# A change to a kernel

A Trainium2 kernel in raw Bass. Each change is traced through the code before it is run; then its result is given, and at the end why.

## The inputs

From the reference program:

~~~python
D_MODEL = 1024
BATCH = 1
SEQ = 512
DEPTH = 1
CHUNK = 64
D_MIX = D_MODEL
D_MLSTM = D_MIX // 2
N_MLSTM_HEADS = 4
DH_MLSTM = D_MLSTM // N_MLSTM_HEADS
CONV_W = 4
D_GMLP = D_MIX - D_MLSTM
N_GMLP_GROUPS = 8
DG_GMLP = D_GMLP // N_GMLP_GROUPS
GMLP_BLOCK = 128
D_IN = 4 * D_MLSTM + 2 * N_MLSTM_HEADS + 2 * D_GMLP
N_EXPERT_GROUPS = 4
EXPERTS_PER_GROUP = 8
N_EXPERTS = N_EXPERT_GROUPS * EXPERTS_PER_GROUP
TOP_K = 2
D_FF_EXPERT = 512
MOE_BLOCK = 128
EPS = 1e-6
DEPTH_2 = 2
N_MIXERS = 2
N_HGRN_LAYERS = (DEPTH_2 + 1) // 2
N_ATTN_LAYERS = DEPTH_2 // 2
HGRN_EXPAND = 128
HGRN_HEADS = D_MODEL // HGRN_EXPAND
HGRN_KEY_DIM = HGRN_EXPAND
HGRN_VAL_DIM = D_MODEL // HGRN_HEADS
HGRN_QK_WIDTH = HGRN_HEADS * HGRN_KEY_DIM
HGRN_V_WIDTH = HGRN_HEADS * HGRN_VAL_DIM
HGRN_IN_WIDTH = 2 * HGRN_QK_WIDTH + 2 * HGRN_V_WIDTH
HGRN_CHUNK = 64
ATTN_HEAD_DIM = 128
DILATED_GROUPS = ((128, 1), (512, 4), (2048, 16))
HEADS_PER_GROUP = 4
N_GROUPS = len(DILATED_GROUPS)
def setup_inputs(seed=0):
    out = dict(first_inputs(seed))
    for name, value in second_inputs(seed + 1).items():
        if name != "x":
            out[name + "_2"] = value
    return out
def setup_inputs(seed=0):
    import zlib
    import numpy as np
    out = dict(_drawn_inputs(seed))
    spreads = {}
    factors = {'b_igate': 64.0,
     'g_gmlp_v': 128.384,
     'b_spatial': 200.0,
     'b_router_group': 3.001,
     'b_router_expert': 3.042,
     'norm_mix_2': 3.174,
     'norm_ffn_2': 3.084,
     'hgrn_lb_logits_2': 2.816,
     'hgrn_out_norm_2': 4.092,
     'final_norm_2': 7.119}
    for name, (base, spread) in spreads.items():
        noise = np.random.default_rng([zlib.crc32(name.encode()), seed]).standard_normal(out[name].shape)
        drawn = base * np.exp(spread * noise) if base else spread * noise
        out[name] = __import__('jax').numpy.asarray(drawn.astype(out[name].dtype))
    for name, factor in factors.items():
        out[name] = (out[name] * factor).astype(out[name].dtype)
    return out
~~~

## The kernel

This version passes the check below. Parts that the changes do not touch are left out, as marked.

~~~python
from contextlib import ExitStack
import numpy as np
import concourse.bass as bass
from concourse import mybir
ALU = mybir.AluOpType
ACT = mybir.ActivationFunctionType
AX = mybir.AxisListType
F32 = mybir.dt.float32
F32R = mybir.dt.float32r
I32 = mybir.dt.int32
U32 = mybir.dt.uint32
P = 128
T = 512
TB = T // P
D = 1024
# ... lines 16 to 24 left out
HH = 8
# ... lines 26 to 56 left out
C_COLS, C_N = columns(("ident", P), ("upper", P), ("strict", P), ("ones", P), ("blocks64", P), ("negmask", P),
# ... lines 58 to 61 left out
P3_COLS, P3_N = columns(("n_mix", 2 * KC), ("n_ffn", 2 * KC), ("lb", 3 * KC), ("og", 1), ("fin", D),
# ... lines 63 to 65 left out
        self.sem, self.n, self.per_trip, self.trip, self.start = sem, 0, 0, None, 0
# ... lines 67 to 80 left out
def build(nc, x_in, weights_in, constants_in, phase1_in, phase2_in, phase3_in, out):
    with ExitStack() as ctx:
        def sem(name):
            return ctx.enter_context(nc.semaphore(name))
# ... lines 85 to 92 left out
        at_b = at_a + 24 * T * 4
# ... lines 94 to 96 left out
        def place(name, shape, at, dt=F32):
            return nc.alloc_sbuf_tensor_at(name, [P] + shape, dt, offset=at)
        KB2 = T * 4
# ... lines 100 to 105 left out
        def cols(tile, table, name):
            at, n = table[name]
            return tile[:, at:at + n]
        ident, ones = cols(con, C_COLS, "ident"), cols(con, C_COLS, "ones")
        eps = cols(con, C_COLS, "eps")
# ... lines 111 to 165 left out
        both, row, lift = tiny("both", [TB, NE]), tiny("row", [TB, NE]), tiny("lift", [TB, NE])
# ... lines 167 to 187 left out
        par3 = place("par3", [P3_N], at_par)
        sq = [place(f"sq{n}", [T], at_a2 + n * KB2) for n in range(2)]
        rms = place("rms", [T], at_a2 + 2 * KB2)
        u_tmp = place("u_tmp", [T], at_a2 + 3 * KB2)
        o_hi = place("o_hi", [HH, T], at_b, F32R)
        o_lo = place("o_lo", [HH, T], at_b + 8 * KB2, F32R)
        fx = place("fx", [2, T], at_b + 16 * KB2)
# ... lines 195 to 201 stand in the diff
        q_dec = [place(f"q_dec{n}", [T], at_a2 + (5 + 2 * n) * KB2) for n in range(2)]
        b_exp = place("b_exp", [2], at_x + 352)
        turn = place("turn", [8], at_x + 576)
        lbs = [place(f"lbs{n}", [KC], at_x + 384 + 32 * n) for n in range(6)]
# ... lines 206 to 217 left out
        at_stat = at_par + P3_COLS["levels"][0] * 4
# ... lines 219 to 231 left out
            width = (256, P, P)[g]
            at = h * 1024 if g == 0 else 4096 + (g - 1) * 2048 + h * 512
            return prob[:, at:at + TB * width].rearrange("p (b s) -> p b s", b=TB)
        def group_order(ap, g):
# ... lines 236 to 243 stand in the diff
        def query_part(pool, p, hh, n):
            w = 64 >> n
            pool.wait_ge(lev_exp, p * 14 + (7 * hh + n + 1))
            if n >= 2:
                pool.wait_ge(lev_ready, p * 16 + (8 * hh + n - 1))
            def view(ap):
                return ap.rearrange("p (n t) -> p n t", t=2 * w)[:, :, w:]
            nc.gpsimd.tensor_tensor(view(q_dec[n % 2][:]), view(fx[:, n % 2]), view(qry[:, hh]), ALU.mult).then_inc(q_ready, 1)
        bank = [ctx.enter_context(nc.psum_tensor(f"bank{n}", [P, T], F32)) for n in range(8)]
# ... lines 253 to 289 left out
        proj_ready, f_sig, f_ready, f_log, run_ready = (sem("proj_ready"), sem("f_sig"), sem("f_ready"), sem("f_log"),
                                                        sem("run_ready"))
        q_taken, v_taken, g_taken = sem("q_taken"), sem("v_taken"), sem("g_taken")
        set_up, gap_to_ref, lev_exp, k_ready, q_ready = (sem("set_up"), sem("gap_to_ref"), sem("lev_exp"),
# ... lines 294 to 301 stand in the diff
        order_stored, order_landed, share_arg, share_exp, share_ready = [
            sem(n) for n in ("order_stored", "order_landed", "share_arg", "share_exp", "share_ready")]
        p_ready, p_turned, pt_ready, ao_sum, ao_hi_ready, ao_lo_ready = [
            sem(n) for n in ("p_ready", "p_turned", "pt_ready", "ao_sum", "ao_hi_ready", "ao_lo_ready")]
# ... lines 306 to 309 left out
        def _(sp):
# ... lines 311 to 315 left out
            with sp.Fori(1, STREAM_END // RAW) as i:
                for j in range(RAW):
                    sp.wait_ge(lo_ready, i * RAW + (j + 1 - RAW))
                    sp.dma_start(raw[:, j], weights_in[bass.ds(i * RAW + j, 1)].rearrange("u p n -> p (u n)")) \
# ... lines 320 to 326 left out
        def _(pe):
# ... lines 328 to 395 left out
            for h in range(H1):
# ... lines 397 to 428 left out
                nc.tensor.matmul(bank[6][:], ones, ml_b[:], start=True, stop=True).then_inc(h_ss, 1)
# ... lines 430 to 551 left out
            def norm(k):
                at = norm_bank(k)
                for c in range(KC):
                    pe.wait_ge(n_sq, KC * k + c + 1)
                    nc.tensor.matmul(at[:], ones, sq[c % 2][:], start=c == 0, stop=c == KC - 1).then_inc(n_sum, 1)
# ... lines 557 to 571 left out
            norm(0)
            normed(0)
            pe.wait_ge(set_up, 5)
            with pe.Fori(0, HH // 2) as p:
# ... lines 576 to 581 stand in the diff
                        pe.wait_ge(q_taken, p * 2 + 2)
                    for half in range(2):
                        out_bank = bank[(2 * j + half) % 4]
                        if j == 2:
                            for b in range(2):
                                tokens = slice((2 * half + b) * P, (2 * half + b) * P + P)
                                mm = token_chunk(out_bank[:, b * 256:b * 256 + 256], j % 2, tokens)
# ... lines 589 to 594 stand in the diff
                            pe.wait_ge(k_ready, p * 14 + (7 * hh + n + 1))
                            pe.wait_ge(q_ready, p * 14 + (7 * hh + n + 1))
                        if n >= 2:
                            pe.wait_ge(lev_taken, p * 16 + (8 * hh + n - 1))
                        for b in range(TB):
                            t = slice(b * P, b * P + P)
# ... lines 601 to 623 stand in the diff
            def ffn(l, u0):
                norm(1 + 2 * l)
                normed(1 + 2 * l)
                def unit(n, done, i=None):
# ... lines 628 to 734 left out
        def _(act):
            steps = Count(act_step)
            def chain(instruction):
                act.wait_ge(act_step, steps.mark(instruction))
            def split(n):
# ... lines 740 to 742 left out
                nc.scalar.activation(w_hi[:, n % 2], raw[:, n % RAW], ACT.Copy).then_inc(hi_ready, 1)
            act.wait_ge(x_landed, 16)
            for b in range(TB):
                if b:
                    act.wait_ge(sq_ready, b)
                nc.scalar.activation(junk[:], res[:, b], ACT.Square, accum_out=small[:, 0, b:b + 1]).then_inc(sq_ready, 1)
            act.wait_ge(rms_arg, 1)
            nc.scalar.activation(small[:, 2], small[:, 1], ACT.Sqrt).then_inc(root_ready, 1)
# ... lines 751 to 754 left out
            for c in range(KC):
                act.wait_ge(turned, c + 1)
                nc.scalar.activation(u_hi[:, c], bank[c % 4][:], ACT.Copy,
                                     scale=cols(par1, P1_COLS, "n1g")[:, c:c + 1]).then_inc(u_hi_ready, 1)
            for n in range(N_IN):
                split(n + 1)
                for half in range(2):
                    q = 2 * n + half
                    ready = (in_ready, n + 1) if half == 0 else (unit_used, n + 1)
                    if q < 8:
                        act.wait_ge(in_conv, q + 1)
                        nc.scalar.activation(qk[:, q], qk[:, q], ACT.Silu).then_inc(qk_ready, 1)
# ... lines 767 to 779 left out
                if n == 1:
                    act.wait_ge(soft_arg, 1)
                    chain(nc.scalar.activation(r_e[0:H1, :], r_e[0:H1, :], ACT.Exp))
                    nc.scalar.activation(r_e[0:H1, :], r_e[0:H1, :], ACT.Ln, bias=1.0).then_inc(soft_log, 1)
                if n == 3:
                    act.wait_ge(rows_ready, 1)
                    nc.scalar.activation(e_neg_m[0:H1, :], e_neg_m[0:H1, :], ACT.Exp, scale=-1.0).then_inc(em_ready, 1)
# ... lines 787 to 793 left out
                if n == 7:
                    act.wait_ge(rms_arg, 2)
                    nc.scalar.activation(small[:, 6], small[:, 5], ACT.Sqrt).then_inc(root_ready, 1)
            for h in range(H1):
# ... lines 798 to 802 left out
                nc.scalar.activation(gm_b[:], gm_a[:], ACT.Square).then_inc(gated_sq, 1)
# ... lines 804 to 806 left out
                nc.scalar.activation(gm_b[:], bank[7][:], ACT.Sqrt, scale=1.0 / 64, bias=eps).then_inc(gated_root, 1)
                act.wait_ge(h_ready, h + 1)
                nc.scalar.activation(ml_b[:], ml_a[:], ACT.Square).then_inc(h_sq, 1)
                act.wait_ge(yg_ready, h + 1)
                nc.scalar.activation(u_hi[:, 4 + h], gm_a[:], ACT.Copy).then_inc(yg_hi, 1)
                act.wait_ge(h_ss, h + 1)
                nc.scalar.activation(ml_b[:], bank[6][:], ACT.Sqrt, scale=1.0 / P, bias=eps).then_inc(h_root, 1)
                act.wait_ge(ym_ready, h + 1)
                nc.scalar.activation(u_hi[:, h], ml_a[:], ACT.Copy).then_inc(ym_hi, 1)
# ... lines 816 to 818 left out
            for b in range(TB):
# ... lines 820 to 822 left out
                nc.scalar.activation(y_rows[:, 0], res[:, b], ACT.Square, accum_out=rms2[:, 0, b:b + 1]).then_inc(sq_ready, 1)
            act.wait_ge(rms_arg, 3)
            nc.scalar.activation(rms2[:, 2], rms2[:, 1], ACT.Sqrt).then_inc(root_ready, 1)
# ... lines 826 to 828 left out
            for c in range(KC):
                act.wait_ge(turned, KC + c + 1)
                nc.scalar.activation(u_hi[:, c], bank[c % 4][:], ACT.Copy).then_inc(u_hi_ready, 1)
            act.wait_ge(router_arg, 1)
            nc.scalar.activation(gap[:], gap[:], ACT.Exp).then_inc(router_exp, 1)
            act.wait_ge(router_arg, 2)
            nc.scalar.activation(best[:, 5], best[:, 4], ACT.Exp).then_inc(router_exp, 1)
            def expert_tokens():
                nc.scalar.activation(xe_hi[:, 0:4], bank[0][:].rearrange("p (c t) -> p c t", c=4), ACT.Copy)
                nc.scalar.activation(xe_hi[:, 4:8], bank[1][:].rearrange("p (c t) -> p c t", c=4), ACT.Copy) \
                    .then_inc(xe_hi_ready, 1)
            def split_of(i, c):
                act.wait_ge(raw_landed[c % RAW], i * (16 * 2 * PER_EXPERT // RAW) + 16 * ((U_MOE + c) // RAW + 1))
                act.wait_ge(unit_used, i * (2 * PER_EXPERT) + (U_MOE + c - 3))
                nc.scalar.activation(hi_slot(c), raw[:, c % RAW], ACT.Copy).then_inc(hi_ready, 1)
            def expert_pair(i, last):
                for b in range(2):
# ... lines 846 to 848 left out
                    end = last and b == 1
                    split_of(i, c0 + 4)
                    act.wait_ge(unit_used, u0 + 2)
                    nc.scalar.activation(gate[:], bank[2][:], ACT.Silu).then_inc(silu_ready, 1)
                    split_of(i, c0 + 5)
                    if not end:
# ... lines 855 to 857 left out
                    nc.scalar.activation(hid_hi[:], bank[4][:].rearrange("p (c t) -> p c t", c=4), ACT.Copy)                         .then_inc(hid_hi_ready, 1)
                    act.wait_ge(xe_turned, e + 2)
                    expert_tokens()
                    if not end:
# ... lines 862 to 864 left out
                    nc.scalar.activation(y_rows[:, b, 0:512], bank[5][:], ACT.Copy)
                    nc.scalar.activation(y_rows[:, b, 512:1024], bank[6][:], ACT.Copy).then_inc(y_ready, 1)
                    if not end:
# ... lines 868 to 878 left out
            with act.If(overflowing(act)):
                with act.Fori(0, N_OVER) as v:
                    act.wait_ge(over_products, v * 4 + 1)
                    nc.scalar.activation(over_xe[:, 0:4], bank[0][:].rearrange("p (c t) -> p c t", c=4), ACT.Copy)
                    nc.scalar.activation(over_xe[:, 4:8], bank[1][:].rearrange("p (c t) -> p c t", c=4), ACT.Copy) \
                        .then_inc(over_copies, 1)
                    act.wait_ge(over_products, v * 4 + 2)
                    nc.scalar.activation(gate[:], bank[2][:], ACT.Silu).then_inc(over_copies, 1)
                    act.wait_ge(over_products, v * 4 + 3)
                    nc.scalar.activation(over_hidt[:], bank[4][:].rearrange("p (c t) -> p c t", c=4), ACT.Copy) \
                        .then_inc(over_copies, 1)
                    act.wait_ge(over_products, v * 4 + 4)
                    nc.scalar.activation(y_rows[:, 0, 0:512], bank[5][:], ACT.Copy)
                    nc.scalar.activation(y_rows[:, 0, 512:1024], bank[6][:], ACT.Copy).then_inc(over_copies, 1)
            for b in range(TB):
# ... lines 894 to 896 left out
                nc.scalar.activation(x_rows[:, 0], res[:, b], ACT.Square, accum_out=rms2[:, 4, b:b + 1]).then_inc(sq_ready, 1)
            act.wait_ge(rms_arg, 4)
            nc.scalar.activation(rms2[:, 6], rms2[:, 5], ACT.Sqrt).then_inc(root_ready, 1)
            def norm(k, wait_chunk):
                for c in range(KC):
# ... lines 902 to 904 left out
                    nc.scalar.activation(sq[c % 2][:], hs[:, c], ACT.Square).then_inc(n_sq, 1)
                act.wait_ge(n_sum, KC * k + KC)
                nc.scalar.activation(rms[:], norm_bank(k)[:], ACT.Sqrt, scale=1.0 / D, bias=eps).then_inc(n_root, 1)
                for c in range(KC):
                    act.wait_ge(u_ready, KC * k + c + 1)
                    nc.scalar.activation(u_hi[:, c], u_tmp[:], ACT.Copy).then_inc(u_hi_ready, 1)
            def split_trip(n, i, per):
                act.wait_ge(raw_landed[n % RAW], i * (16 * per // RAW) + 16 * (n // RAW + 1))
                act.wait_ge(unit_used, i * per + (n - 1))
                nc.scalar.activation(w_hi[:, n % 2], raw[:, n % RAW], ACT.Copy).then_inc(hi_ready, 1)
# ... lines 915 to 920 stand in the diff
                act.wait_ge(proj_ready, p * 4 + 1)
                nc.scalar.activation(fx[:, 0], bank[0][:], ACT.Sigmoid).then_inc(f_sig, 1)
                act.wait_ge(unit_used, p * 4 + (U_HG + 1))
                nc.scalar.activation(fx[:, 1], bank[1][:], ACT.Sigmoid).then_inc(f_sig, 1)
                split_trip(U_HG + 2, p, 4)
                for hh in range(2):
                    act.wait_ge(f_ready, p * 2 + (hh + 1))
                    nc.scalar.activation(fx[:, hh], fx[:, hh], ACT.Ln).then_inc(f_log, 1)
# ... lines 929 to 965 stand in the diff
                base = l * FC
                norm(1 + 2 * l, lambda c: act.wait_ge(h_added, 24 * l + c + 1))
                def unit(n, chunk, slot, i=None):
# ... lines 969 to 976 left out
                    nc.scalar.activation(f_gate[s][:], bank[2 * s][:], ACT.Silu).then_inc(f_silu, 1)
                    act.wait_ge(f_prod, at(chunk + 1))
                    dst = hid2_hi[:, slot] if i is None else hid2_hi[:, bass.ds(i * 4 + slot, 1)].rearrange("p c t -> p (c t)")
                    nc.scalar.activation(dst, f_hid[s][:], ACT.Copy).then_inc(f_hi, 1)
# ... lines 981 to 996 left out
            for g in range(3):
                for half in range(2):
# ... lines 999 to 1001 left out
                    for b in range(2):
                        nc.scalar.activation(vals[:, g, 2 * b:2 * b + 2, half * 256:half * 256 + 256],
                                             bank[b][:].rearrange("p (b c) -> p b c", b=2), ACT.Copy).then_inc(v_ready, 1)
                for pair in range(2):
                    for kind in range(2):
                        split(U_QKV + 6 * g + 2 + 2 * pair + kind + 1)
                    for half in range(2):
# ... lines 1009 to 1011 left out
                        nc.scalar.activation(pr, pr, ACT.Exp, scale=DH_SCALE).then_inc(sc_exp, 1)
            act.wait_ge(share_arg, 1)
            for g in range(3):
                last = nc.scalar.activation(share[:, g], share[:, g], ACT.Exp, scale=DH_SCALE)
            last.then_inc(share_exp, 1)
            for m in range(3 * AH):
# ... lines 1018 to 1021 left out
                last = nc.scalar.activation(flat[:, 0:T], bank[at][:], ACT.Copy)
                if g == 0:
                    last = nc.scalar.activation(flat[:, T:T + 384], bank[at + 1][:, 0:384], ACT.Copy)
                last.then_inc(pt_ready, 1)
                act.wait_ge(ao_sum, m + 1)
                nc.scalar.activation(natural_order(ao_hi[:, m], g), group_order(bank[at + 2][:], g), ACT.Copy) \
# ... lines 1028 to 1031 left out
            for b in range(TB):
                act.wait_ge(fin_turned, b + 1)
                for half in range(2):
                    if b or half:
                        act.wait_ge(sq_ready, 4 * TB + 2 * b + half)
                    nc.scalar.activation(out_sq[:], bank[2 * b + half][:], ACT.Square,
                                         accum_out=out_rms[:, half, b:b + 1]).then_inc(sq_ready, 1)
            act.wait_ge(rms_arg, 5)
            nc.scalar.activation(out_rms[:, 4], out_rms[:, 3], ACT.Sqrt).then_inc(root_ready, 1)
        @block.vector
        def _(dve):
            steps = Count(dve_step)
            def chain(instruction):
                dve.wait_ge(dve_step, steps.mark(instruction))
            def split(n):
                dve.wait_ge(hi_ready, n + 1)
                nc.vector.tensor_tensor(w_lo[:, n % 2], raw[:, n % RAW], w_hi[:, n % 2].bitcast(F32), ALU.subtract) \
# ... lines 1049 to 1056 left out
            nc.vector.tensor_tensor(wif_lo[:], cols(par1, P1_COLS, "w_if").rearrange("p (k c) -> p k c", k=KC),
                                    wif_hi[:].bitcast(F32), ALU.subtract).then_inc(narrow_lo, 1)
            split(0)
            for c in range(KC):
                dve.wait_ge(u_hi_ready, c + 1)
                nc.vector.scalar_tensor_tensor(u_lo[:, c], bank[c % 4][:], cols(par1, P1_COLS, "n1g")[:, c:c + 1],
                                               u_hi[:, c].bitcast(F32), ALU.mult, ALU.subtract).then_inc(u_lo_ready, 1)
# ... lines 1064 to 1083 left out
            for n in range(N_IN):
                split(n + 1)
                for half in range(2):
# ... lines 1087 to 1093 left out
                    for back in (1, 2, 3):
                        last = nc.vector.scalar_tensor_tensor(qk[:, q, back:], src[:, 0:T - back], tap[3 - back],
# ... lines 1096 to 1115 left out
            for h in range(H1):
# ... lines 1117 to 1128 left out
                bias = cols(par1, P1_COLS, "b_sp")[:, h * P:(h + 1) * P].unsqueeze(1).to_broadcast([P, TB, P])
# ... lines 1130 to 1135 left out
                for j in range(TB):
                    at = (bank[1][:], bank[2][:, 0:384], bank[3][:, 0:256], bank[3][:, 256:384])[j]
                    last = nc.vector.scalar_tensor_tensor(dec[:, j, j * P:], at, DH_SCALE, dec[:, j, j * P:],
# ... lines 1139 to 1179 left out
            nc.vector.tensor_tensor(wr_lo[:], cols(par2, P2_COLS, "w_r").rearrange("p (k c) -> p k c", k=KC),
                                    wr_hi[:].bitcast(F32), ALU.subtract).then_inc(narrow_lo, 1)
# ... lines 1182 to 1199 left out
            nc.vector.tensor_tensor(gap[:], logit[:, :, 0:EG], over_last(best[:, 0], EG), ALU.subtract).then_inc(router_arg, 1)
# ... lines 1201 to 1208 left out
            nc.vector.tensor_tensor(best[:, 4], best[:, 3], best[:, 2], ALU.subtract).then_inc(router_arg, 1)
# ... lines 1210 to 1251 left out
            def expert_tokens():
                nc.vector.tensor_tensor(xe_lo[:, 0:4], bank[0][:].rearrange("p (c t) -> p c t", c=4),
                                        xe_hi[:, 0:4].bitcast(F32), ALU.subtract)
                nc.vector.tensor_tensor(xe_lo[:, 4:8], bank[1][:].rearrange("p (c t) -> p c t", c=4),
                                        xe_hi[:, 4:8].bitcast(F32), ALU.subtract).then_inc(xe_lo_ready, 1)
            def split_of(i, c):
                dve.wait_ge(hi_ready, i * (2 * PER_EXPERT) + (U_MOE + c + 1))
                nc.vector.tensor_tensor(lo_slot(c), raw[:, c % RAW], hi_slot(c).bitcast(F32), ALU.subtract).then_inc(lo_ready, 1)
            def expert_pair(i, last):
                for b in range(2):
# ... lines 1262 to 1264 left out
                    end = last and b == 1
# ... lines 1266 to 1270 left out
                    if not end:
                        split_of(i, c0 + 6)
                    dve.wait_ge(hid_hi_ready, e + 1)
                    nc.vector.tensor_tensor(hid_lo[:], bank[4][:].rearrange("p (c t) -> p c t", c=4),
                                            hid_hi[:].bitcast(F32), ALU.subtract).then_inc(hid_lo_ready, 1)
                    if not end:
# ... lines 1277 to 1279 left out
                    if not end:
# ... lines 1281 to 1296 left out
            for k in range(2):
                for b in range(TB):
                    last = nc.vector.scalar_tensor_tensor(res[:, b], y_pairs[:, b, k], weight[:, k, b:b + 1], res[:, b],
# ... lines 1300 to 1308 left out
            chain(nc.vector.reciprocal(rms2[:, 7], rms2[:, 6]))
# ... lines 1310 to 1316 left out
            def norm(k, gains):
                dve.wait_ge(n_root, k + 1)
                chain(nc.vector.reciprocal(rms[:], rms[:]))
                for c in range(KC):
# ... lines 1321 to 1325 left out
                    nc.vector.tensor_tensor(u_lo[:, c], u_tmp[:], u_hi[:, c].bitcast(F32), ALU.subtract) \
                        .then_inc(u_lo_ready, 1)
            def split_trip(n, i, per):
                dve.wait_ge(hi_ready, i * per + (n + 1))
                nc.vector.tensor_tensor(w_lo[:, n % 2], raw[:, n % RAW], w_hi[:, n % 2].bitcast(F32), ALU.subtract) \
# ... lines 1331 to 1342 left out
            g_mix, g_ffn = cols(par3, P3_COLS, "n_mix"), cols(par3, P3_COLS, "n_ffn")
# ... lines 1344 to 1346 left out
            nc.vector.tensor_tensor(lb_view, lb_view, lbs[0][:].unsqueeze(1).to_broadcast([P, 3, KC]), ALU.subtract) \
# ... lines 1348 to 1352 left out
            chain(nc.vector.reciprocal(lbs[2][:], lbs[1][:]))
            low, span = lbs[3], lbs[4]
            chain(nc.vector.tensor_tensor(low[:], lb_view[:, 0], lbs[2][:], ALU.mult))
# ... lines 1356 to 1361 stand in the diff
                for hh in range(2):
                    h = bass.ds(p * 2 + hh, 1)
                    dve.wait_ge(f_sig, p * 2 + (hh + 1))
                    chain(nc.vector.tensor_scalar(fx[:, hh], fx[:, hh], span[:, h], low[:, h], ALU.mult, ALU.add))
                    nc.vector.tensor_scalar(key[:, hh], fx[:, hh], -1.0, 1.0, ALU.mult, ALU.add).then_inc(f_ready, 1)
                split_trip(U_HG + 2, p, 4)
# ... lines 1368 to 1374 stand in the diff
                        if n < 7:
                            w = 64 >> n
                            dve.wait_ge(lev_exp, p * 14 + (7 * hh + n + 1))
# ... lines 1378 to 1412 stand in the diff
                base = l * FC
                norm(1 + 2 * l, g_ffn[:, l * KC:l * KC + KC])
                def unit(n, chunk, slot, i=None):
# ... lines 1416 to 1425 left out
                    c = slice(slot, slot + 1) if i is None else bass.ds(i * 4 + slot, 1)
                    nc.vector.tensor_tensor(hid2_lo[:, c].rearrange("p c t -> p (c t)"), f_hid[s][:],
                                            hid2_hi[:, c].bitcast(F32).rearrange("p c t -> p (c t)"), ALU.subtract) \
# ... lines 1429 to 1442 left out
            cos, sin = cols(par3, P3_COLS, "cos"), cols(par3, P3_COLS, "sin")
            band = cols(par3, P3_COLS, "band")
# ... lines 1445 to 1490 left out
            for g in range(3):
                last = nc.vector.tensor_tensor(share[:, g], nat[g][:, :, 0:AH], top[:], ALU.subtract)
# ... lines 1493 to 1498 left out
            chain(nc.vector.reciprocal(den[:], den[:]))
            for g in range(3):
                nc.vector.tensor_tensor(share[:, g], share[:, g], den[:], ALU.mult).then_inc(share_ready, 1)
            for m in range(3 * AH):
# ... lines 1503 to 1505 left out
                nc.vector.tensor_tensor(natural_order(ao_lo[:, m], g), group_order(bank[at + 2][:], g),
                                        natural_order(ao_hi[:, m].bitcast(F32), g), ALU.subtract).then_inc(ao_lo_ready, 1)
# ... lines 1508 to 1513 left out
            chain(nc.vector.reciprocal(out_rms[:, 5], out_rms[:, 4]))
            for b in range(TB):
                if b >= 2:
                    dve.wait_ge(out_stored[b % 2], 16)
                for half in range(2):
                    c = slice(half * T, half * T + T)
                    last = nc.vector.scalar_tensor_tensor(out_tile[b % 2][:, c], bank[2 * b + half][:], out_rms[:, 5, b:b + 1],
                                                          cols(par3, P3_COLS, "fin")[:, c], ALU.mult, ALU.mult)
                last.then_inc(fin_ready, 1)
        @block.gpsimd
        def _(pool):
# ... lines 1525 to 1536 left out
            for b in range(TB):
                for k in range(2):
                    nc.gpsimd.indirect_dma_start(
                        out=slot_table, out_offset=bass.IndirectOffsetOnAxis(ap=dest[:, k, b:b + 1], axis=0),
# ... lines 1541 to 1548 left out
            def gather(e):
                nc.gpsimd.indirect_dma_start(
                    out=x_rows[:, e % 2], out_offset=None, in_=token_rows,
                    in_offset=bass.IndirectOffsetOnAxis(ap=slots[:, e, 0:1], axis=0),
# ... lines 1553 to 1555 left out
            for e in range(NE):
                pool.wait_ge(y_ready, e + 1)
                nc.gpsimd.indirect_dma_start(
                    out=pair_rows, out_offset=bass.IndirectOffsetOnAxis(ap=slots[:, e, 1:2], axis=0),
# ... lines 1560 to 1566 left out
            with pool.If(overflowing(pool)):
                for v in range(N_OVER):
                    at_unit = pool.value_load(over_int[0:1, v:v + 1]) * PER_EXPERT + U_MOE
                    pool.dma_start(over_weights[:], weights_in[bass.ds(at_unit, 4)].rearrange("u p n -> p u n"))                         .then_inc(over_w, 16)
                    nc.gpsimd.indirect_dma_start(
                        out=x_rows[:, 0], out_offset=None, in_=token_rows,
                        in_offset=bass.IndirectOffsetOnAxis(ap=over_slots[:, v, 0:1], axis=0),
                        bounds_check=T - 1, oob_is_err=False).then_inc(over_x, 16)
                    pool.wait_ge(over_products, v * 4 + 2)
                    pool.dma_start(over_weights[:, 0:2], weights_in[bass.ds(at_unit + 4, 2)].rearrange("u p n -> p u n"))                         .then_inc(over_w, 16)
                    pool.wait_ge(over_copies, v * 4 + 4)
                    nc.gpsimd.indirect_dma_start(
                        out=pair_rows, out_offset=bass.IndirectOffsetOnAxis(ap=over_slots[:, v, 1:2], axis=0),
# ... lines 1580 to 1584 left out
            pool.dma_start(par3[:], phase3_in).then_inc(params_landed, 16)
            pool.wait_ge(u_lo_ready, 3 * KC)
            for tile in (k_dec[0], k_dec[1], q_dec[0], q_dec[1], ws):
                nc.gpsimd.memset(tile[:], 0.0).then_inc(set_up, 1)
            with pool.Fori(0, HH // 2) as p:
                for hh in range(2):
                    if hh == 0:
# ... lines 1592 to 1598 stand in the diff
                        x3 = fx[:, n % 2].rearrange("p (n t) -> p n t", t=2 * w)
                        ref = r3[:, :, w - 1:w].to_broadcast([P, T // (2 * w), w])
                        if n >= 2:
                            pool.wait_ge(k_ready, p * 14 + (7 * hh + n - 1))
                            pool.wait_ge(q_ready, p * 14 + (7 * hh + n - 1))
                        nc.gpsimd.tensor_tensor(x3[:, :, 0:w], ref, r3[:, :, 0:w], ALU.subtract)
                        nc.gpsimd.tensor_tensor(x3[:, :, w:], r3[:, :, w:], ref, ALU.subtract).then_inc(gap_to_ref, 1)
# ... lines 1606 to 1615 left out
            def sub_max(m):
# ... lines 1617 to 1619 left out
                nc.gpsimd.tensor_tensor(pr, pr, stat[g][:, :, h:h + 1].to_broadcast(list(pr.shape)), ALU.subtract) \
# ... lines 1621 to 1722 left out
def phase3(a):
# ... lines 1724 to 1731 left out
    key, query = t, s
# ... lines 1733 to 1756 left out
~~~

## The check

Each version is built for the chip and then run in the instruction-level simulator with its race detector on. The run must end, and the outputs must be finite and agree with the reference within bounds. A version can fail by a data race, a semaphore race, a deadlock, NaN or inf, wrong values, a read of memory that it has not written, or a refusal by the build. The simulator fills memory that was never written with NaN and refuses most reads of bytes that still belong to an earlier tile.

## Change 1, to the kernel above

~~~diff
--- before.py
+++ after.py
@@ -195,7 +195,10 @@
         key = place("key", [2, T], at_b + 18 * KB2)
         run = place("run", [2, T], at_b + 20 * KB2)
         qry = place("qry", [2, T], at_b + 22 * KB2)
-        sg = place("sg", [2, T], at_b + 24 * KB2)
+        far_q = place("far_q", [T], at_b + 24 * KB2)
+        far_k = place("far_k", [T], at_b + 25 * KB2)
+        o_raw = place("o_raw", [HH, T], at_b)
+        o_tmp = place("o_tmp", [HH, T], at_b + 8 * KB2)
         val = place("val", [TB, 256], at_b + 26 * KB2)
         ws = place("ws", [TB, T], at_a2)
         k_dec = [place(f"k_dec{n}", [T], at_a2 + (4 + 2 * n) * KB2) for n in range(2)]
@@ -236,8 +239,10 @@
             return ap.rearrange("q (r p) -> q p r", r=STEP[g])
         def natural_order(ap, g):
             return ap.rearrange("q (p r) -> q p r", r=STEP[g])
+        def head_of(tile, p, hh):
+            return tile[:, bass.ds(p * 2 + hh, 1)].rearrange("p h t -> p (h t)")
         lb_tile = cols(par3, P3_COLS, "lb")
-        HG_STEPS = 2 + 2 * 4
+        HG_STEPS = 2 + 2 * 2 + 2
         PROJ_ATTN = 4 * (HH // 2) + FC
         def norm_bank(k):
             return bank[0 if k else 7]
@@ -294,8 +299,8 @@
                                                          sem("k_ready"), sem("q_ready"))
         lev_ready, lev_taken = sem("lev_ready"), sem("lev_taken")
         far_exp, far_kq, far_ready, far_taken = sem("far_exp"), sem("far_kq"), sem("far_ready"), sem("far_taken")
-        o_sum, o_sq, o_ss, o_root, o_ready, o_hi_ready, o_lo_ready = [
-            sem(n) for n in ("o_sum", "o_sq", "o_ss", "o_root", "o_ready", "o_hi_ready", "o_lo_ready")]
+        o_sum, o_sq, o_gated, o_ss, o_root, o_ready, o_hi_ready, o_lo_ready = [
+            sem(n) for n in ("o_sum", "o_sq", "o_gated", "o_ss", "o_root", "o_ready", "o_hi_ready", "o_lo_ready")]
         f_silu, f_prod, f_hi, f_lo = sem("f_silu"), sem("f_prod"), sem("f_hi"), sem("f_lo")
         v_ready, rope_mul, rope_ready, sc_ready, sc_max, sc_gap, sc_exp, sc_sum = [
             sem(n) for n in ("v_ready", "rope_mul", "rope_ready", "sc_ready", "sc_max", "sc_gap", "sc_exp", "sc_sum")]
@@ -576,6 +581,8 @@
                 for j in range(4):
                     pe.wait_ge(hi_ready, p * 4 + (U_HG + j + 1))
                     pe.wait_ge(lo_ready, p * 4 + (U_HG + j + 1))
+                    if j == 1:
+                        pe.wait_ge(f_sig, p * 2 + 1)
                     if j == 2:
                         pe.wait_ge(f_ready, p * 2 + 2)
                     if j == 3:
@@ -589,6 +596,18 @@
                         else:
                             mm = feature_chunk(out_bank[:], j % 2, half)
                         mm.then_inc(proj_ready if half == 0 else unit_used, 1)
+                    if j >= 2:
+                        pe.wait_ge(far_kq, p * 2 + (j - 1))
+                        if j == 3:
+                            pe.wait_ge(far_taken, p * 2 + 1)
+                        nc.tensor.matmul(bank[6][:, 0:128], far_k[:, 0:128], far_q[:, 0:128], start=True, stop=True)
+                        nc.tensor.matmul(bank[6][:, 128:384], far_k[:, 384:512], far_q[:, 128:384], start=True, stop=True)
+                        nc.tensor.matmul(bank[7][:, 0:256], far_k[:, 128:256], far_q[:, 128:384], start=True, stop=True)
+                        nc.tensor.matmul(bank[7][:, 256:384], far_k[:, 256:384], far_q[:, 384:512], start=True, stop=True)                             .then_inc(far_ready, 1)
+                def head_square(hh):
+                    pe.wait_ge(o_sq, p * 2 + (hh + 1))
+                    pe.wait_ge(o_gated, p * 2 + (hh + 1))
+                    nc.tensor.matmul(bank[2 + hh][:], ones, (far_q, far_k)[hh][:], start=True, stop=True).then_inc(o_ss, 1)
                 for hh in range(2):
                     for n in range(8):
                         if n < 7:
@@ -601,23 +620,17 @@
                             left, right = (k_dec[n % 2][:, t], q_dec[n % 2][:, t]) if n < 7 else (key[:, hh, t], qry[:, hh, t])
                             mm = nc.tensor.matmul(bank[4 + n % 2][:, t], left, right, start=True, stop=True)
                         mm.then_inc(lev_ready, 1)
-                    pe.wait_ge(far_kq, p * 2 + (hh + 1))
-                    k_far, q_far = k_dec[0], q_dec[0]
-                    nc.tensor.matmul(bank[6][:, 0:128], k_far[:, 0:128], q_far[:, 0:128], start=True, stop=True)
-                    nc.tensor.matmul(bank[6][:, 128:384], k_far[:, 384:512], q_far[:, 128:384], start=True, stop=True)
-                    nc.tensor.matmul(bank[7][:, 0:256], k_far[:, 128:256], q_far[:, 128:384], start=True, stop=True)
-                    nc.tensor.matmul(bank[7][:, 256:384], k_far[:, 256:384], q_far[:, 384:512], start=True, stop=True) \
-                        .then_inc(far_ready, 1)
+                        if hh == 1 and n == 1:
+                            head_square(0)
                     pe.wait_ge(lev_taken, p * 16 + (8 * hh + 8))
                     pe.wait_ge(far_taken, p * 2 + (hh + 1))
                     if hh == 0:
                         pe.wait_ge(v_taken, p * 2 + 2)
                     for b in range(TB):
-                        mm = nc.tensor.matmul(bank[6][:, b * P:], val[:, b, hh * P:hh * P + P], ws[:, b, 0:T - b * P],
+                        mm = nc.tensor.matmul(bank[hh][:, b * P:], val[:, b, hh * P:hh * P + P], ws[:, b, 0:T - b * P],
                                               start=b == 0, stop=b == TB - 1)
                     mm.then_inc(o_sum, 1)
-                    pe.wait_ge(o_sq, p * 2 + (hh + 1))
-                    nc.tensor.matmul(bank[7][:], ones, fx[:, 0], start=True, stop=True).then_inc(o_ss, 1)
+                head_square(1)
             pe.wait_ge(o_hi_ready, HH)
             pe.wait_ge(o_lo_ready, HH)
             out_rows(U_HGO, HH, o_hi, o_lo)
@@ -915,6 +928,22 @@
             norm(0, lambda c: act.wait_ge(h0_ready, c + 1))
             act.wait_ge(lb_arg, 1)
             nc.scalar.activation(lb_tile, lb_tile, ACT.Exp).then_inc(lb_exp, 1)
+            def far_exponentials(p, hh):
+                act.wait_ge(run_ready, p * 2 + (hh + 1))
+                nc.scalar.activation(far_q[:, 0:256], run[:, hh, 128:384], ACT.Exp)
+                nc.scalar.activation(far_q[:, 384:512], run[:, hh, 384:512], ACT.Exp)
+                for b in range(3):
+                    end = run[:, hh, b * P + P - 1:b * P + P]
+                    nc.scalar.activation(far_k[:, b * P:b * P + P], run[:, hh, b * P:b * P + P], ACT.Exp, bias=end, scale=-1.0)
+                nc.scalar.activation(b_exp[:], run[:, hh, 255:384:128], ACT.Exp).then_inc(far_exp, 1)
+            def far_scores(p, hh):
+                act.wait_ge(far_ready, p * 2 + (hh + 1))
+                nc.scalar.activation(ws[:, 0, 128:512], bank[6][:, 0:384], ACT.Copy)
+                nc.scalar.activation(ws[:, 1, 128:384], bank[7][:, 0:256], ACT.Copy)
+                nc.scalar.activation(ws[:, 2, 128:256], bank[7][:, 256:384], ACT.Copy).then_inc(far_taken, 1)
+            def head_squares(p, hh):
+                act.wait_ge(o_sum, p * 2 + (hh + 1))
+                nc.scalar.activation((far_q, far_k)[hh][:], bank[hh][:], ACT.Square).then_inc(o_sq, 1)
             with act.Fori(0, HH // 2) as p:
                 split_trip(U_HG + 1, p, 4)
                 act.wait_ge(lo_ready, p * 4 + (U_HG + 2))
@@ -929,37 +958,32 @@
                 act.wait_ge(unit_used, p * 4 + (U_HG + 2))
                 for hh in range(2):
                     nc.scalar.activation(qry[:, hh], bank[2 + hh][:], ACT.Silu).then_inc(q_taken, 1)
+                far_exponentials(p, 0)
                 split_trip(U_HG + 3, p, 4)
                 act.wait_ge(unit_used, p * 4 + (U_HG + 3))
                 for hh in range(2):
-                    nc.scalar.activation(val[:, 2 * hh:2 * hh + 2], bank[hh][:].rearrange("p (b c) -> p b c", b=2), ACT.Copy) \
-                        .then_inc(v_taken, 1)
+                    nc.scalar.activation(val[:, 2 * hh:2 * hh + 2], bank[hh][:].rearrange("p (b c) -> p b c", b=2), ACT.Copy)                         .then_inc(v_taken, 1)
+                far_scores(p, 0)
+                far_exponentials(p, 1)
                 split_trip(U_HG + 4, p, 4)
                 act.wait_ge(unit_used, p * 4 + (U_HG + 4))
                 for hh in range(2):
-                    nc.scalar.activation(sg[:, hh], bank[2 + hh][:], ACT.Silu).then_inc(g_taken, 1)
+                    nc.scalar.activation(head_of(o_raw, p, hh), bank[2 + hh][:], ACT.Silu).then_inc(g_taken, 1)
                 for hh in range(2):
                     for n in range(7):
                         act.wait_ge(gap_to_ref, p * 14 + (7 * hh + n + 1))
                         nc.scalar.activation(fx[:, n % 2], fx[:, n % 2], ACT.Exp).then_inc(lev_exp, 1)
-                    act.wait_ge(k_ready, p * 14 + (7 * hh + 7))
-                    act.wait_ge(q_ready, p * 14 + (7 * hh + 7))
-                    nc.scalar.activation(fx[:, 0, 0:384], run[:, hh, 128:512], ACT.Exp)
-                    for b in range(3):
-                        end = run[:, hh, b * P + P - 1:b * P + P]
-                        nc.scalar.activation(fx[:, 1, b * P:b * P + P], run[:, hh, b * P:b * P + P], ACT.Exp, bias=end, scale=-1.0)
-                    nc.scalar.activation(b_exp[:], run[:, hh, 255:384:128], ACT.Exp).then_inc(far_exp, 1)
-                    act.wait_ge(far_ready, p * 2 + (hh + 1))
-                    nc.scalar.activation(ws[:, 0, 128:512], bank[6][:, 0:384], ACT.Copy)
-                    nc.scalar.activation(ws[:, 1, 128:384], bank[7][:, 0:256], ACT.Copy)
-                    nc.scalar.activation(ws[:, 2, 128:256], bank[7][:, 256:384], ACT.Copy).then_inc(far_taken, 1)
-                    act.wait_ge(o_sum, p * 2 + (hh + 1))
-                    nc.scalar.activation(fx[:, 0], bank[6][:], ACT.Square).then_inc(o_sq, 1)
+                        if hh == 1 and n == 1:
+                            head_squares(p, 0)
+                            far_scores(p, 1)
+                head_squares(p, 1)
+                for hh in range(2):
+                    norm_of = (far_q, far_k)[hh]
                     act.wait_ge(o_ss, p * 2 + (hh + 1))
-                    nc.scalar.activation(fx[:, 1], bank[7][:], ACT.Sqrt, scale=1.0 / P, bias=eps).then_inc(o_root, 1)
+                    nc.scalar.activation(norm_of[:], bank[2 + hh][:], ACT.Sqrt, scale=1.0 / P, bias=eps).then_inc(o_root, 1)
+                for hh in range(2):
                     act.wait_ge(o_ready, p * 2 + (hh + 1))
-                    nc.scalar.activation(o_hi[:, bass.ds(p * 2 + hh, 1)].rearrange("p h t -> p (h t)"), fx[:, 0], ACT.Copy) \
-                        .then_inc(o_hi_ready, 1)
+                    nc.scalar.activation(head_of(o_hi, p, hh), head_of(o_tmp, p, hh), ACT.Copy).then_inc(o_hi_ready, 1)
             for n in range(U_HGO, U_HGO + 4):
                 split(n + 1)
             def ffn(l, u0):
@@ -1356,6 +1380,19 @@
             chain(nc.vector.tensor_scalar(span[:], low[:], -1.0, 1.0, ALU.mult, ALU.add))
             reset = cols(par3, P3_COLS, "reset")
             levels = cols(par3, P3_COLS, "levels").bitcast(U32).rearrange("p (n t) -> p n t", n=8)
+            def far_sides(p, hh):
+                dve.wait_ge(q_taken, p * 2 + (hh + 1))
+                dve.wait_ge(far_exp, p * 2 + (hh + 1))
+                nc.vector.tensor_tensor(far_q[:, 0:256], far_q[:, 0:256], qry[:, hh, 128:384], ALU.mult)
+                chain(nc.vector.tensor_tensor(far_q[:, 384:512], far_q[:, 384:512], qry[:, hh, 384:512], ALU.mult))
+                chain(nc.vector.tensor_tensor(far_k[:, 0:384], far_k[:, 0:384], key[:, hh, 0:384], ALU.mult))
+                nc.vector.tensor_scalar(far_k[:, 384:512], far_k[:, 0:128], b_exp[:, 0:1], None, ALU.mult)
+                nc.vector.tensor_scalar(far_q[:, 256:384], far_q[:, 384:512], b_exp[:, 1:2], None, ALU.mult)                     .then_inc(far_kq, 1)
+            def gate_outputs(p, hh):
+                dve.wait_ge(g_taken, p * 2 + (hh + 1))
+                dve.wait_ge(o_sum, p * 2 + (hh + 1))
+                raw_out = head_of(o_raw, p, hh)
+                nc.vector.scalar_tensor_tensor(raw_out, bank[hh][:], cols(par3, P3_COLS, "og"), raw_out, ALU.mult, ALU.mult)                     .then_inc(o_gated, 1)
             with dve.Fori(0, HH // 2) as p:
                 steps.enter(p, HG_STEPS)
                 split_trip(U_HG + 1, p, 4)
@@ -1368,7 +1405,9 @@
                 for hh in range(2):
                     dve.wait_ge(f_log, p * 2 + (hh + 1))
                     nc.vector.tensor_tensor_scan(run[:, hh], reset, fx[:, hh], 0.0, ALU.mult, ALU.add).then_inc(run_ready, 1)
+                far_sides(p, 0)
                 split_trip(U_HG + 3, p, 4)
+                far_sides(p, 1)
                 split_trip(U_HG + 4, p, 4)
                 for hh in range(2):
                     for n in range(9):
@@ -1378,35 +1417,26 @@
                             if n >= 2:
                                 dve.wait_ge(lev_ready, p * 16 + (8 * hh + n - 1))
                             view = lambda ap: ap.rearrange("p (n t) -> p n t", t=2 * w)[:, :, 0:w]
-                            nc.vector.tensor_tensor(view(k_dec[n % 2][:]), view(fx[:, n % 2]), view(key[:, hh]), ALU.mult) \
-                                .then_inc(k_ready, 1)
+                            nc.vector.tensor_tensor(view(k_dec[n % 2][:]), view(fx[:, n % 2]), view(key[:, hh]), ALU.mult)                                 .then_inc(k_ready, 1)
+                        if hh == 1 and n == 1:
+                            gate_outputs(p, 0)
                         if n >= 1:
                             dve.wait_ge(lev_ready, p * 16 + (8 * hh + n))
                             if n >= 2:
                                 dve.wait_ge(lev_taken, p * 16 + (8 * hh + n - 1))
                             nc.vector.memset(turn[:, n - 1:n], 0.0)
                             nc.vector.copy_predicated(ws[:, :, 0:P], levels[:, n - 1].unsqueeze(1).to_broadcast([P, TB, P]),
-                                                      bank[4 + (n - 1) % 2][:].rearrange("p (b t) -> p b t", b=TB)) \
-                                .then_inc(lev_taken, 1)
-                    k_far, q_far = k_dec[0], q_dec[0]
-                    dve.wait_ge(far_exp, p * 2 + (hh + 1))
-                    chain(nc.vector.tensor_tensor(k_far[:, 0:384], fx[:, 1, 0:384], key[:, hh, 0:384], ALU.mult))
-                    nc.vector.tensor_tensor(q_far[:, 0:256], fx[:, 0, 0:256], qry[:, hh, 128:384], ALU.mult)
-                    chain(nc.vector.tensor_tensor(q_far[:, 384:512], fx[:, 0, 256:384], qry[:, hh, 384:512], ALU.mult))
-                    nc.vector.tensor_scalar(k_far[:, 384:512], k_far[:, 0:128], b_exp[:, 0:1], None, ALU.mult)
-                    nc.vector.tensor_scalar(q_far[:, 256:384], q_far[:, 384:512], b_exp[:, 1:2], None, ALU.mult) \
-                        .then_inc(far_kq, 1)
+                                                      bank[4 + (n - 1) % 2][:].rearrange("p (b t) -> p b t", b=TB))                                 .then_inc(lev_taken, 1)
+                gate_outputs(p, 1)
+                for hh in range(2):
+                    norm_of = (far_q, far_k)[hh]
                     dve.wait_ge(o_root, p * 2 + (hh + 1))
-                    chain(nc.vector.reciprocal(fx[:, 1], fx[:, 1]))
-                    chain(nc.vector.scalar_tensor_tensor(fx[:, 0], bank[6][:], cols(par3, P3_COLS, "og"), fx[:, 1],
-                                                         ALU.mult, ALU.mult))
-                    dve.wait_ge(g_taken, p * 2 + 2)
-                    nc.vector.tensor_tensor(fx[:, 0], fx[:, 0], sg[:, hh], ALU.mult).then_inc(o_ready, 1)
+                    chain(nc.vector.reciprocal(norm_of[:], norm_of[:]))
+                    nc.vector.tensor_tensor(head_of(o_tmp, p, hh), head_of(o_raw, p, hh), norm_of[:], ALU.mult)                         .then_inc(o_ready, 1)
+                for hh in range(2):
                     dve.wait_ge(o_hi_ready, p * 2 + (hh + 1))
-                    h = bass.ds(p * 2 + hh, 1)
-                    nc.vector.tensor_tensor(o_lo[:, h].rearrange("p h t -> p (h t)"), fx[:, 0],
-                                            o_hi[:, h].bitcast(F32).rearrange("p h t -> p (h t)"), ALU.subtract) \
-                        .then_inc(o_lo_ready, 1)
+                    nc.vector.tensor_tensor(head_of(o_lo, p, hh), head_of(o_tmp, p, hh), head_of(o_hi, p, hh).bitcast(F32),
+                                            ALU.subtract).then_inc(o_lo_ready, 1)
             steps.leave(HH // 2)
             add_rows(U_HGO, 2, None)
             def ffn(l, u0):
@@ -1592,7 +1622,9 @@
                         pool.wait_ge(run_ready, p * 2 + 2)
                         pool.wait_ge(q_taken, p * 2 + 2)
                     else:
-                        pool.wait_ge(o_lo_ready, p * 2 + 1)
+                        pool.wait_ge(k_ready, p * 14 + 7)
+                        pool.wait_ge(q_ready, p * 14 + 7)
+                        pool.wait_ge(lev_ready, p * 16 + 7)
                     for n in range(7):
                         w = 64 >> n
                         r3 = run[:, hh].rearrange("p (n t) -> p n t", t=2 * w)
~~~

### Trace

1. Hunks in order.
- Placement: `sg` gives way to `far_q`, `far_k` (at_b+24 and +25 KB2). `o_raw` lies on `o_hi`, `o_tmp` on `o_lo`.
- `head_of` is added; `HG_STEPS` becomes 8; semaphore `o_gated` is added.
- PE: an `f_sig` wait at j=1; far matmuls (banks 6, 7) move into j=2 and j=3; `head_square` writes bank 2+hh; `o_sum` output moves from bank 6 to bank hh.
- ACT: `far_exponentials`, `far_scores`, `head_squares`; the gate Silu goes to `o_raw`; Sqrt reads bank 2+hh.
- DVE: `far_sides`, `gate_outputs`, and a new ending with `o_tmp` and `o_lo`.
- Pool: at hh=1 it waits on `k_ready`, `q_ready` and `lev_ready` instead of `o_lo_ready`.

2. Space and aliases. KB2 is 2048 bytes; `o_hi` takes 8 KB2 from at_b, `o_lo` the next 8, then `fx` 16-18, `key` 18-20, `run` 20-22, `qry` 22-24, `far_q` 24, `far_k` 25, `val` from 26. Nothing grows. For one head, `o_raw` is written by Silu, gated in place, and read into `o_tmp`. `o_hi` overwrites `o_raw` after `o_ready`, and `o_lo` overwrites `o_tmp` in the subtraction that reads it element for element. Earlier tenants of at_b are in lines left out.

3. `HG_STEPS`. Chains per trip: two on `fx`, two in each `far_sides` (4), two reciprocals. The total 8 equals `2 + 2 * 2 + 2`.

4. Is there a cycle through the projections, p=0? PE j=1 waits `f_sig` 1, which needs only `proj_ready` 1 from j=0. PE j=2 issues its projection, then waits `far_kq` 1. ACT reaches `far_exponentials(p, 0)` after j=1's unit and `run_ready` 1; DVE makes the scans after `split_trip(U_HG + 2, p, 4)`, then `far_sides(p, 0)`. Neither needs PE past j=2's projection. ACT's `far_scores(p, 0)` waits `far_ready` 1, given by j=2. Then `far_exponentials(p, 1)` gives `far_exp` 2, `far_sides(p, 1)` gives `far_kq` 2, and j=3, which waits for `far_taken` 1, proceeds. DVE's `split_trip(U_HG + 3, p, 4)` precedes `far_sides(p, 1)`, so j=3 has its weights. No cycle; for p=3 the values are 7 and 8, in the same order.

5. Are `far_q`, `far_k` and `b_exp` overwritten early? Head 1's exponentials follow `far_ready` 1, itself after `far_kq` 1. `head_squares(p, 0)` overwrites `far_q` before `far_scores(p, 1)`; the question is whether PE's second far product still reads it. It waits `o_sum` p*2+1, set by matmuls issued after j=3's far products, and the Trainium skill's tensor-engine page says matmuls start and end in program order. The next trip's write follows the ACT waits on `o_ready` p*2+2. All 512 columns of both are written before PE reads: 0:256, 384:512 and 256:384 of `far_q`; 0:384 and 384:512 of `far_k`. Closed.

6. `ws`. Head 1's far block is written after `head_squares(p, 0)` has waited for `o_sum`. Head 1's first `copy_predicated` follows `gate_outputs(p, 0)`, with the same wait. So head 0's output product has read `ws` before either write.

7. Level buffers at hh=1. `q_dec` at n=0 and 1 has no `lev_ready` wait in `query_part`; the new `pool.wait_ge(lev_ready, p * 16 + 7)` covers levels 0 to 6. `k_dec` is covered by DVE's own n=8 wait for p*16+8. Pool's write into `fx` is covered by `k_ready` and `q_ready` p*14+7. The removed ACT waits on those two leave a question for the next trip's Sigmoid into `fx`. ACT waits `o_sum` p*2+2, and PE waited for p*14+14 of both before that. Closed.

8. The hh=1 middle. ACT does n=0 and 1, then waits `o_sum` p*2+1. DVE does `k_dec` for n=0 and 1, then `gate_outputs(p, 0)` on the same count. PE gives that count after `lev_taken` p*16+8 and `far_taken` p*2+1, both earlier. PE then reaches level 1 and `head_square(0)`, with `o_sq` and `o_gated` due. No deadlock.

9. Banks against PE. Banks 0 and 1 take `o_sum` after `v_taken` p*2+2. The next trip's j=0 rewrites them after `head_square(1)` waited for both `o_sq` and `o_gated`. Banks 2 and 3 take the norm sums after the Silu reads, through `g_taken` and `o_gated`. The next j=1 follows `f_sig` p*2+1, which ACT gives after its Sqrt reads. Banks 6 and 7 are reused only after `far_taken`. PE against a reader is ordered throughout.

10. Banks between ACT and DVE. ACT: `act.wait_ge(o_sum, p * 2 + (hh + 1))`, then Square reads `bank[hh][:]`. DVE: `dve.wait_ge(o_sum, p * 2 + (hh + 1))`, then `scalar_tensor_tensor` reads `bank[hh][:]`. Does anything put one before the other? `gate_outputs` waits for `g_taken` and `o_sum`, not `o_sq`. `head_squares` does not wait for `o_gated`. PE waits for both, but afterwards.

11. For hh=1 on trip 0, DVE has finished its n=8 (PE's `o_sum` waits `lev_taken` 16), and ACT has finished `far_scores` (PE waits `far_taken` 2). Both engines then stand on `o_sum` reaching 2 and start together on all 128 partitions and 512 columns of bank 1. The old code read bank 6 on ACT first and on DVE only after `o_root`. The Trainium skill's PSUM page says two engines on one bank and quadrant at once raise `PSUM_COLLISION`, a ScalarE read with a VectorE read included, and that the readers mostly get wrong data. Every trip has this pair. No write is involved, so a detector that looks only for a write would let it through.

12. Values. The sum of squares is of the ungated output in bank hh; the result is output times `og` times Silu gate over the root, the same product as before. `far_q` and `far_k` hold the old operands. DVE's reads of `raw_out`'s result follow `o_root`, after PE waited for `o_gated`, so that same-engine read is ordered.

13. Weighing. Waits, aliases, counts and arithmetic close. One fault remains: unordered ACT and DVE reads of one PSUM bank, near-simultaneous at hh=1 on every trip. If the detector holds banks to the documented rule, it stops there on trip 0; if it asks for a write, the version should pass. The forecast is a PSUM bank conflict, with real doubt.

Verdict before the run: it fails with a data race (chance of passing: 46 in 100).

### Result

The version failed with a data race.

~~~text
PsumBankConflict: PSUM bank conflict (core 0): DVE READ(bank0) and the earlier Activation READ(bank0) both use PSUM bank 0, partitions 0-31, and nothing orders them: the earlier instruction is Activation instruction #571 and engine DVE is only synchronized with Activation instructions through #570.
Prior Instruction I-7794 : ACT Activation wait:S[o_sum]>=R[Activation_tmp_7696] out=[dt.float32@far_q_140_set:[[512, 128], [1, 512]]] in=[dt.float32@bank0_set:[[512, 128], [1, 512]], 0, 1, 0] func=ActivationFunctionType.Square  update:S[o_sq]++1
Current Instruction I-9496 : DVE TensorScalarPtr out=[dt.float32@o_raw_142_set:R[DVE_tmp_9494][[4096, 128], [1, 512]]] in=[dt.float32@bank0_set:[[512, 128], [1, 512]], dt.float32@par3_129_set+56:[[4409, 128], [1, 1]], dt.float32@o_raw_142_set:R[DVE_tmp_9494][[4096, 128], [1, 512]]] op0=AluOpType.mult reverse0=False op1=AluOpType.mult reverse1=False apply_transpose=False is_tensor_scalar_addr=False is_scalar_tensor_tensor=True is_tensor_tensor_scan=False negate_second_output=False  update:S[o_gated]++1
~~~

## Trying a fix

Step 10 found it: I-7794, Square updating o_sq, and I-9496, the TensorScalarPtr updating o_gated, both read bank0. DVE is synchronized through Activation #570, not Square #571. gate_outputs must also wait for that head's o_sq; this covers bank 1, step 11's case, too.

~~~diff
--- before.py
+++ after.py
@@ -1392,4 +1392,5 @@
                 dve.wait_ge(g_taken, p * 2 + (hh + 1))
                 dve.wait_ge(o_sum, p * 2 + (hh + 1))
+                dve.wait_ge(o_sq, p * 2 + (hh + 1))
                 raw_out = head_of(o_raw, p, hh)
                 nc.vector.scalar_tensor_tensor(raw_out, bank[hh][:], cols(par3, P3_COLS, "og"), raw_out, ALU.mult, ALU.mult)                     .then_inc(o_gated, 1)
~~~

Square increments o_sq on completion, so DVE now reads banks 0 and 1 after ACT. No cycle appears: Square needs o_sum, not o_gated, and in the middle of hh=1 ACT has already given the lev_exp count DVE used for n=1. No count of chains or bytes changes. The remaining risk is a fault hidden behind this stop, such as an alias with a left-out tenant of at_b, or a value error. Chance of passing: 87 in 100.

The patched version passed the check.

The run confirms that the added `o_sq` wait ends the conflict report and that no second fault shows in the simulator; the patched version was not run on a chip. It cures the fault: the second read now follows the first. It gives up only the overlap of those two reads. The kept `o_sum` wait adds no order, since `o_sq` already implies it. The printed lines show no other place to mend.

## Why change 1 failed

The rule that decides the case is on the Trainium skill's PSUM page: no two engines may use one bank and quadrant at once, reads against reads included. Before the change, ACT's Square read bank 6 first, and DVE read it only after `o_root`, which follows `o_sq` through PE. A run on a chip can go wrong: the page reports `PSUM_COLLISION` and mostly wrong data for colliding ScalarE and VectorE reads. The overlap of this pair on a chip was not run.

The trace in hindsight. Step 10 decided it, and it holds. Step 11 works out the pair for hh=1 on bank 1; the run stopped earlier, at hh=0 on bank 0, which step 10 covers. The doubt in steps 11 and 13, whether the detector asks for a write, is settled: two reads were reported. Step 2 left the earlier tenants of at_b to lines left out; the patched version, which only adds a wait, shows no fault there in the simulator.

To carry over. When a change lets ACT and DVE both read a PSUM bank after one producer's semaphore, check that a wait, or a chain of waits through another engine, puts one read after the other wherever they share a quadrant, because two reads of one bank and quadrant conflict too.
